# A change to a kernel

A Trainium2 kernel in Tile for eight cores. Each change is traced through the code before it is run; then its result is given, and at the end why.

## The inputs

From the reference program:

~~~python
D_MODEL = 1024
BATCH = 1
SEQ = 512
DEPTH = 2
CTX_LEN = 256
GRID_W = 64
N_MIXERS = 2
N_CONV_LAYERS = (DEPTH + 1) // 2
N_RET_LAYERS = DEPTH // 2
CONV_WIDTH = 31
RET_HEADS = 4
RET_DK = D_MODEL // RET_HEADS
RET_DV = D_MODEL // RET_HEADS
RET_QK = RET_HEADS * RET_DK
RET_V = RET_HEADS * RET_DV
RET_IN = 2 * RET_QK + 3 * RET_V
RET_CHUNK = 128
FFN_DIM = ((8 * D_MODEL // 3 + 127) // 128) * 128
FFN_CONV_WIDTH = 3
ROPE_BASE = 10000.0
NORM_EPS = 1e-6
GN_EPS = 1e-5
kernel_name = "hybrid_conformer_retention_dit"
_drawn_inputs = setup_float32
def setup_float32(seed: int = 0) -> dict:
    key = jax.random.key(0)
    ks = jax.random.split(key, 32)
    f32 = jnp.float32
    d, f = D_MODEL, FFN_DIM
    na, nb = N_CONV_LAYERS, N_RET_LAYERS
    def nrm(k, shape, scale):
        return jax.random.normal(k, shape, f32) * scale
    base_decay = jnp.asarray(np.log(-np.log(1.0 - 2.0 ** (-5.0 - np.arange(RET_HEADS)))), dtype=f32)
    return {
        "x": nrm(ks[0], (BATCH, SEQ, d), 1.0),
        "c": nrm(ks[1], (BATCH, d), 1.0),
        "ctx": nrm(ks[2], (BATCH, CTX_LEN, d), 1.0),
        "c_ctx": nrm(ks[3], (d,), 1.0),
        "ada_w": nrm(ks[4], (DEPTH, d, 6 * d), 0.5 * d ** -0.5),
        "ada_b": nrm(ks[5], (DEPTH, 6 * d), 0.01),
        "norm1_g": 1.0 + nrm(ks[6], (DEPTH, d), 0.02),
        "norm2_g": 1.0 + nrm(ks[7], (DEPTH, d), 0.02),
        "conv_pw1_w": nrm(ks[8], (na, d, 2 * d), d ** -0.5),
        "conv_pw1_b": nrm(ks[9], (na, 2 * d), 0.01),
        "conv_dw_w": nrm(ks[10], (na, CONV_WIDTH, d), CONV_WIDTH ** -0.5),
        "conv_dw_b": nrm(ks[11], (na, d), 0.01),
        "conv_ln_g": 1.0 + nrm(ks[12], (na, d), 0.02),
        "conv_ln_b": nrm(ks[13], (na, d), 0.01),
        "conv_pw2_w": nrm(ks[14], (na, d, d), d ** -0.5),
        "conv_pw2_b": nrm(ks[15], (na, d), 0.01),
        "ret_w_in": nrm(ks[16], (nb, d, RET_IN), d ** -0.5),
        "ret_w_out": nrm(ks[17], (nb, RET_V, d), RET_V ** -0.5),
        "ret_decay_f": base_decay[None, :] + nrm(ks[18], (nb, RET_HEADS), 0.01),
        "ret_decay_b": base_decay[None, :] + nrm(ks[19], (nb, RET_HEADS), 0.01),
        "ret_gn_f": 1.0 + nrm(ks[20], (nb, RET_V), 0.02),
        "ret_gn_b": 1.0 + nrm(ks[21], (nb, RET_V), 0.02),
        "ffn_w_in": nrm(ks[22], (DEPTH, d, 2 * f), d ** -0.5),
        "ffn_dw_w": nrm(ks[23], (DEPTH, FFN_CONV_WIDTH, f), FFN_CONV_WIDTH ** -0.5),
        "ffn_dw_b": nrm(ks[24], (DEPTH, f), 0.01),
        "ffn_w_out": nrm(ks[25], (DEPTH, f, d), f ** -0.5),
        "final_g": 1.0 + nrm(ks[26], (d,), 0.02),
    }
def setup_float32(seed=0):
    import zlib
    import numpy as np
    out = dict(_drawn_inputs(seed))
    spreads = {}
    factors = {'ada_b': 2.978,
     'norm1_g': 5.068,
     'norm2_g': 6.264,
     'conv_pw1_b': 8.0,
     'conv_dw_b': 8.0,
     'conv_ln_g': 8.0,
     'conv_ln_b': 8.0,
     'conv_pw2_b': 8.0,
     'ret_gn_f': 8.0,
     'ret_gn_b': 8.0,
     'ffn_dw_b': 8.0,
     'final_g': 2.792}
    for name, (base, spread) in spreads.items():
        noise = np.random.default_rng([zlib.crc32(name.encode()), seed]).standard_normal(out[name].shape)
        drawn = base * np.exp(spread * noise) if base else spread * noise
        out[name] = __import__('jax').numpy.asarray(drawn.astype(out[name].dtype))
    for name, factor in factors.items():
        out[name] = (out[name] * factor).astype(out[name].dtype)
    return out
def setup_inputs():
    return {k: jnp.asarray(v).astype(jnp.bfloat16) for k, v in setup_float32(0).items()}
~~~

## The kernel

This version passes the check below.

~~~python
import numpy as np
import concourse.bass as bass
from concourse import mybir
from concourse.libnrt import PhysicalAddress, get_dma_mask_from_physical
from concourse.kernels.custom_comms.subchip_allgather import plan
AX = ("core_a", "core_b", "hbm")
BF = mybir.dt.bfloat16
F32 = mybir.dt.float32
ACTF = mybir.ActivationFunctionType
OP = mybir.AluOpType
GROUPS = [list(range(8))]
NX, NC = 64, 32
NE = 448
TABW = NE + 512 + 4 + 4
def input_shard_spec():
    return {
        "x": (None, AX, None),
        "ctx": (None, AX, None),
        "conv_dw_w": (None, None, AX),
        "conv_dw_b": (None, AX),
        "ffn_dw_w": (None, None, AX),
        "ffn_dw_b": (None, AX),
    }
def _tables():
    import ml_dtypes
    bf = ml_dtypes.bfloat16
    ident = np.eye(128, dtype=np.float32)
    perm = np.zeros((128, 128), np.float32)
    for m in range(64):
        perm[m + 64, m] = -1.0
        perm[m, m + 64] = 1.0
    t = np.arange(512)
    pos = [(t // 64).astype(np.float32), (t % 64).astype(np.float32)]
    fr = 10000.0 ** (-np.arange(64, dtype=np.float32) / 64.0)
    fr = np.concatenate([fr, fr])[:, None]
    ib = np.concatenate([ident, perm], axis=1).astype(bf)
    rope = np.zeros((2, 128, 2048), np.float32)
    tab = np.zeros((8, 128, TABW), np.float32)
    j = np.arange(128)
    n = np.arange(NE)
    for s in range(2):
        tq = (64 * np.arange(8)[:, None] + 32 * s + np.arange(32)[None, :]).reshape(-1)
        rope[s, :, 0:512] = np.cos(fr * pos[s])
        rope[s, :, 512:1024] = np.sin(fr * pos[s])
        for d in range(2):
            rope[s, :, 1024 + 256 * d:1280 + 256 * d] = np.cos(fr * pos[d][tq])
            rope[s, :, 1536 + 256 * d:1792 + 256 * d] = np.sin(fr * pos[d][tq])
        for c in range(s, 8, 2):
            tab[c, :, :NE] = (64 * (n // 32 - 6) + 32 * s + n % 32)[None, :] - j[:, None]
            tab[c, :, NE:NE + 256] = tq + 1.0
            tab[c, :, NE + 256:NE + 512] = 512.0 - tq
            for q in range(2):
                tab[c, :, NE + 512 + q] = 255.0 - (j + 128 * q)
                tab[c, :, NE + 514 + q] = j + 128 * q
            tab[c, :, NE + 516 + c // 2] = 1.0
    return ib, rope.astype(bf), tab
def kernel(tc, ins, outs):
    nc = tc.nc
    ib_np, rope_np, tab_np = _tables()
    ib_d = nc.inline_tensor(ib_np, name="ibt")
    rope_d = nc.inline_tensor(rope_np, name="ropet")
    tab_d = nc.inline_tensor(tab_np, name="tabt")
    from contextlib import ExitStack
    with ExitStack() as es:
        cp = es.enter_context(tc.sbuf_pool(name="cst", bufs=1))
        wk = es.enter_context(tc.sbuf_pool(name="wrk", bufs=2))
        pp = es.enter_context(tc.psum_pool(name="psum", bufs=6))
        pq = es.enter_context(tc.psum_pool(name="psumq", bufs=2))
        with tc.manual_schedule(engines={mybir.EngineType.SP, mybir.EngineType.PE, mybir.EngineType.Activation, mybir.EngineType.DVE}):
            _body(tc, nc, ins, outs, cp, wk, pp, pq, ib_d, rope_d, tab_d)
def _body(tc, nc, ins, outs, cp, wk, pp, pq, ib_d, rope_d, tab_d):
    sy, ac, ve, gp, te = nc.sync, nc.scalar, nc.vector, nc.gpsimd, nc.tensor
    SHARE = {"adaB": "g5", "ada1": "g5", "fin1": "g5", "fin0": "g1", "hq": "g1", "adaA": "g2", "rope": "g2",
             "pw2": "g3", "rout": "g3", "rin": "g4", "oall": "g4", "diag": "g6", "pT": "g6",
             "pw1": "g7", "sg": "g7", "xrow": "g8", "orow": "g8", "tab": "g9", "ya": "g9"}
    for _b in range(2):
        for _f in range(3):
            SHARE[f"act1{_b}{_f}"] = f"act0{_b}{_f}"
            SHARE[f"aa1{_b}{_f}"] = f"aa0{_b}{_f}"
    def T(shape, dt, name):
        return cp.tile(list(shape), dt, name=name, tag=SHARE.get(name, name), bufs=1)
    def W(shape, dt, tag, bufs=1):
        return wk.tile(list(shape), dt, name=tag, tag=tag, bufs=bufs)
    def PS(shape, dt=F32):
        return pp.tile(list(shape), dt, name="ps", tag="ps")
    def PQ(shape, dt=F32):
        return pq.tile(list(shape), dt, name="pq", tag="pq")
    def xchg(dst, src, pat, mode="repeat"):
        with tc.collective(replica_groups=GROUPS, shared_outs=[dst], sems=1) as cc:
            (recv,) = cc.sems
            inc = cc.remote_dma_broadcast_einops(dst, src, remote_sem=recv, **{mode: pat})
            cc.wait_inc(recv, inc, acquire=[dst])
    def pair_x(dst, src):
        with tc.collective(replica_groups=GROUPS, shared_outs=[dst], sems=2) as cc:
            passed = cc.remote_sem_update_broadcast(cc.sems[1]).ins
            for arm in tc.SwitchCoreId([mybir.EngineType.Pool], n=128):
                me = arm.pa.phys
                (other,) = [w.dst for w in plan(2, 0)[me].writes if w.dst != me]
                pa = PhysicalAddress.from_phys(other)
                cc.remote_dma(dst, src, remote_sem=cc.sems[0], pid=pa.pnc, routing_id=pa.rid,
                              dma_engine_mask=get_dma_mask_from_physical(me, other))
            cc.wait_inc(cc.sems[0], 16, acquire=[dst])
            cc.wait_inc(cc.sems[1], passed.remote_sem_inc(), acquire=[dst])
    dum = T([1, 2], F32, "dum")
    ve.memset(dum[:], 1.0)
    def table(f):
        ac.activation(dum[:, 1:2], dum[:, 0:1], f)
    t2 = T([128, 128], BF, "t2")
    ve.memset(t2[:], 0.0)
    t2f = T([24, 128], BF, "t2f")
    ve.memset(t2f[:], 0.0)
    crow = T([16, 128], BF, "crow")
    ib = T([128, 256], BF, "ib")
    xrow = T([96, 1024], BF, "xrow")
    t1 = T([128, 128], BF, "t1")
    ac.dma_start(out=crow[0:8, :], in_=ins["c"][0, :].rearrange("(k f) -> k f", f=128))
    ac.dma_start(out=ib[:], in_=ib_d[:, :])
    ac.dma_start(out=crow[8:16, :], in_=ins["c_ctx"][:].rearrange("(k f) -> k f", f=128))
    table(ACTF.Silu)
    ident = ib[:, 0:128]
    perm = ib[:, 128:256]
    pid = sy.partition_id()
    ada = ins["ada_w"]
    adaA = T([128, 8, 256], BF, "adaA")
    adv = ada.rearrange("l (k p) n -> l p k n", p=128)
    def split(dst, src, n):
        K = 8
        for a in range(0, K, K // n):
            sy.dma_start(out=dst[:, a:a + K // n], in_=src[:, a:a + K // n])
    gp.dma_start(out=xrow[0:64, :], in_=ins["x"][0])
    split(adaA, adv[0][:, :, bass.ds(pid * 256, 256)], 2)
    ac.dma_start(out=xrow[64:96, :], in_=ins["ctx"][0])
    gp.dma_start(out=t1[0:96, :], in_=ins["ada_b"].rearrange("l (t f) -> (l t) f", f=128))
    gp.dma_start(out=t1[96:112, :], in_=ins["norm1_g"].rearrange("l (t f) -> (l t) f", f=128))
    gp.dma_start(out=t1[112:128, :], in_=ins["norm2_g"].rearrange("l (t f) -> (l t) f", f=128))
    gp.dma_start(out=t2[35:66, :], in_=ins["conv_dw_w"][0])
    gp.dma_start(out=t2[34:35, :], in_=ins["conv_dw_b"][:, :])
    pw1 = T([128, 8, 2, 128], BF, "pw1")
    pw1v = ins["conv_pw1_w"][0].rearrange("(k p) (g n) -> p k g n", p=128, g=2)
    for a in range(0, 8, 4):
        for g in (1, 0):
            sy.dma_start(out=pw1[:, a:a + 4, g, :], in_=pw1v[:, a:a + 4, g, bass.ds(pid * 128, 128)])
    sy.dma_start(out=t2[32:34, :], in_=ins["conv_pw1_b"][0].rearrange("(g n) -> g n", g=2)[:, bass.ds(pid * 128, 128)])
    sy.dma_start(out=t2[0:8, :], in_=ins["final_g"][:].rearrange("(t f) -> t f", f=128))
    sy.dma_start(out=t2[8:16, :], in_=ins["conv_ln_g"][0].rearrange("(t f) -> t f", f=128))
    sy.dma_start(out=t2[16:24, :], in_=ins["conv_ln_b"][0].rearrange("(t f) -> t f", f=128))
    sy.dma_start(out=t2[24:32, :], in_=ins["conv_pw2_b"][0].rearrange("(t f) -> t f", f=128))
    def load_t2f():
        for ft in range(3):
            w = 128 if ft < 2 else 96
            sy.dma_start(out=t2f[6 * ft:6 * ft + 6, 0:w], in_=ins["ffn_dw_w"].rearrange("l t f -> (l t) f")[:, 128 * ft:128 * ft + w])
            sy.dma_start(out=t2f[18 + 2 * ft:20 + 2 * ft, 0:w], in_=ins["ffn_dw_b"][:, 128 * ft:128 * ft + w])
    gt = T([1, 64], BF, "gt")
    ng = [0]
    def gate(ap):
        sy.dma_start(out=gt[0:1, 2 * ng[0]:2 * ng[0] + 2], in_=ap)
        ng[0] += 1
    pw2v = ins["conv_pw2_w"][0].rearrange("(k p) n -> p k n", p=128)
    def split2(dst, src):
        for a in range(8):
            for h in range(2):
                sy.dma_start(out=dst[:, a, 512 * h:512 * h + 512], in_=src[:, a, 512 * h:512 * h + 512])
    def load_fin(l):
        fin = T([128, 8, 2, 352], BF, f"fin{l}")
        v = ins["ffn_w_in"][l].rearrange("(k p) (g n) -> p k g n", p=128, g=2)
        for a in range(8):
            sy.dma_start(out=fin[:, a, :, :], in_=v[:, a, :, bass.ds(pid * 352, 352)])
        return fin
    def load_wout(l, fts, wo, rows=None):
        v = ins["ffn_w_out"][l].rearrange("(r f) n -> r f n", r=8)
        for ft in fts:
            m = 128 if ft < 2 else 96
            w = cp.tile([128, 8, 1024], BF, name=f"wout{l}_{ft}", tag=("woA", "woB", "g3")[ft], bufs=1)
            wo.append(w)
            load_wrows(l, ft, w, range(8) if rows is None else rows)
        return wo
    def load_wrows(l, ft, w, rows):
        m = 128 if ft < 2 else 96
        v = ins["ffn_w_out"][l].rearrange("(r f) n -> r f n", r=8)
        for r in rows:
            for h0, h1 in ((0, 512), (512, 1024)):
                sy.dma_start(out=w[0:m, r, h0:h1], in_=v[r, 128 * ft:128 * ft + m, h0:h1])
    ones = T([128, 128], BF, "ones")
    ve.memset(ones[:], 1.0 / 1024.0)
    ln16 = T([128, 1], F32, "ln16")
    ve.memset(ln16[:], -float(np.log(16.0)))
    ARS = ACTF.Abs_reciprocal_sqrt
    eps6 = T([128, 1], F32, "eps6")
    ve.memset(eps6[:], 1e-6)
    eps5 = T([128, 1], F32, "eps5")
    ve.memset(eps5[:], 1e-5)
    LT = [512, 256]
    NT = [NX, NC]
    ub = [T([128, LT[b] + 30], BF, f"u{b}") for b in range(2)]
    for b in range(2):
        ve.memset(ub[b][:, 0:15], 0.0)
        ve.memset(ub[b][:, LT[b] + 15:LT[b] + 30], 0.0)
    def bc2(ap, n):
        return ap.unsqueeze(2).to_broadcast([128, ap.shape[1], n])
    def bc1(ap, k):
        return ap.unsqueeze(1).to_broadcast([128, k, ap.shape[1]])
    csil = T([16, 128], BF, "csil")
    ac.activation(csil[:], crow[:], ACTF.Silu)
    table(ARS)
    pt = PQ([128, 128], BF)
    te.transpose(pt[:, 0:16], csil[:], ident[0:16, 0:16])
    cT = T([128, 2, 8], BF, "cT")
    ve.tensor_copy(cT[:], pt[:, 0:16].rearrange("p (a k) -> p a k", a=2))
    xT = [T([128, 8, NX], F32, "xTx"), T([128, 8, NC], F32, "xTc")]
    xp = []
    for half in range(2):
        pt = PS([128, 4, 96], BF)
        xp.append(pt)
        for q in range(4):
            k = 4 * half + q
            te.transpose(pt[:, q, :], xrow[:, 128 * k:128 * k + 128], ident[0:96, 0:96])
        ve.tensor_copy(xT[0][:, 4 * half:4 * half + 4, :], pt[:, :, 0:64])
    def mods_mm(aw, ntile):
        pm = PQ([128, ntile, 2])
        for k in range(8):
            for i in range(ntile):
                te.matmul(pm[:, i, :], aw[:, k, 128 * i:128 * i + 128], cT[:, :, k],
                          start=(i == 0 and k == 0), stop=(i == ntile - 1 and k == 7), skip_group_check=True)
        return pm
    def mods_x(pm, ntile, name):
        mm = T([128, ntile * 2], F32, name + "m")
        ve.tensor_copy(mm[:], pm[:].rearrange("p a b -> p (a b)"))
        ma = T([128, 8, ntile * 2], F32, name)
        xchg(ma[:], mm[:], "R p f -> S p R f")
        return ma
    def sq_half(b, h):
        n = NT[b]
        sq = W([128, 4, n], BF, f"sq{b}", 2)
        ac.activation(sq[:], xT[b][:, 4 * h:4 * h + 4], ACTF.Square)
        return sq
    def rms_mm(b, sqs):
        pm = PQ([128, NT[b]])
        for k in range(8):
            te.matmul(pm[:], ones[:], sqs[k // 4][:, k % 4, :], start=(k == 0), stop=(k == 7))
        return pm
    def rms_rs(b, pm):
        rs = W([128, NT[b]], F32, f"rs{b}")
        ac.activation(rs[:], pm[:], ARS, bias=eps6[:])
        return rs
    pmA = mods_mm(adaA, 2)
    modA = mods_x(pmA, 2, "modA")
    sq0 = [[sq_half(0, h) for h in range(2)]]
    for half in range(2):
        ve.tensor_copy(xT[1][:, 4 * half:4 * half + 4, :], xp[half][:, :, 64:96])
    sq0.append([sq_half(1, h) for h in range(2)])
    pm0 = [rms_mm(b, sq0[b]) for b in range(2)]
    rs0 = [rms_rs(b, pm0[b]) for b in range(2)]
    table(ACTF.Tanh)
    pt = PQ([128, 128], BF)
    te.transpose(pt[:], t1[:], ident)
    P1 = T([128, 128], F32, "P1")
    ve.tensor_copy(P1[:], pt[:])
    adab = [P1[:, 0:48], P1[:, 48:96]]
    n1g = [P1[:, 96:104], P1[:, 104:112]]
    n2g = [P1[:, 112:120], P1[:, 120:128]]
    def norm_mul(b, v):
        n = NT[b]
        t = W([128, 8, n], F32, f"nt{b}")
        for h in range(2):
            q = slice(4 * h, 4 * h + 4)
            ve.tensor_tensor(t[:, q], xT[b][:, q], v(q), OP.mult)
        return t
    def by_rs(b, rs):
        return lambda q: bc1(rs[:], 4)
    def by_A(b, A):
        return lambda q: bc2(A[:, q, b], NT[b])
    def gather(jobs, name):
        tiles = []
        for b, t, v, S, np_ in jobs:
            tiles.append(cp.tile([128, np_, 8 // np_, 8, NT[b]], BF, name=name + f"a{b}", tag=f"hall{b}", bufs=2))
        n_s = sum(jb[4] for jb in jobs)
        gets = []
        with tc.collective(replica_groups=GROUPS, shared_outs=[x[:] for x in tiles], sems=n_s) as cc:
            waits = []
            for (b, t, v, S, np_), ha in zip(jobs, tiles):
                n = NT[b]
                h = T([128, 8, n], BF, f"h{b}")
                w = 8 // np_
                for a in range(np_):
                    for hh_ in range(a * w // 4, (a * w + w) // 4):
                        q = slice(4 * hh_, 4 * hh_ + 4)
                        ve.tensor_tensor(t[:, q], t[:, q], v(q), OP.mult)
                        ve.tensor_tensor(h[:, q], t[:, q], bc2(S[:, q, b], n), OP.add)
                    sem = cc.sems[len(waits)]
                    inc = cc.remote_dma_broadcast_einops(ha[:, a], h[:, a * w:a * w + w], remote_sem=sem, repeat="R p k t -> S p k R t")
                    waits.append((sem, inc, ha[:, a]))
                gets.append(lambda k, ha=ha, w=w: ha[:, k // w, k % w])
            for sem, inc, ap in waits:
                cc.wait_inc(sem, inc, acquire=[ap])
        return gets
    t0 = [norm_mul(b, by_rs(b, rs0[b])) for b in range(2)]
    M0 = T([128, 48, 2], F32, "M0")
    A1 = [T([128, 8, 2], F32, f"A1_{l}") for l in range(2)]
    A2 = [T([128, 8, 2], F32, f"A2_{l}") for l in range(2)]
    ve.tensor_tensor(M0[:, 0:16, :], modA[:].rearrange("p r (i b) -> p (r i) b", b=2), bc2(adab[0][:, 0:16], 2), OP.add)
    ve.scalar_tensor_tensor(A1[0][:], M0[:, 8:16, :], 1.0, bc2(n1g[0], 2), OP.add, OP.mult)
    adaB = T([128, 8, 512], BF, "adaB")
    hA = gather([(b, t0[b], by_A(b, A1[0]), M0[:, 0:8, :], 2 - b) for b in range(2)], "n1_0")
    gate(hA[1](0)[0:1, 0, 0:2])
    split(adaB, adv[0][:, :, bass.ds(pid * 512 + 2048, 512)], 8)
    load_t2f()
    pw2 = T([128, 8, 1024], BF, "pw2")
    split2(pw2, pw2v)
    fin0 = load_fin(0)
    pt = PQ([128, 128], BF)
    te.transpose(pt[:], t2[:], ident)
    P2 = T([128, 128], F32, "P2")
    ve.tensor_copy(P2[:], pt[:])
    fing, lng, lnb, pw2b = P2[:, 0:8], P2[:, 8:16], P2[:, 16:24], P2[:, 24:32]
    pw1ba, pw1bg, dwb, dww = P2[:, 32:33], P2[:, 33:34], P2[:, 34:35], P2[:, 35:66]
    hbg = T([128, 1], F32, "hbg")
    ve.tensor_scalar(hbg[:], pw1bg, 0.5, None, OP.mult)
    diag = T([128, 31, 128], BF, "diag")
    for j in range(31):
        ve.tensor_scalar(diag[:, j, :], ident, dww[:, j:j + 1], None, OP.mult)
    def pw1f(b):
        n = LT[b]
        pg = PS([128, n])
        pa = PS([128, n])
        for hf in range(2):
            for g, p in ((1, pg), (0, pa)):
                for k in range(4 * hf, 4 * hf + 4):
                    te.matmul(p[:], pw1[:, k, g, :], hA[b](k), start=(k == 0), stop=(k == 7), skip_group_check=True)
        th = W([128, n], F32, f"xa{b}")
        ac.activation(th[:], pg[:], ACTF.Tanh, bias=hbg[:], scale=0.5)
        a2 = W([128, n], F32, f"nt{b}")
        ve.tensor_scalar(a2[:], pa[:], pw1ba, 0.5, OP.add, OP.mult)
        ve.scalar_tensor_tensor(ub[b][:, 15:15 + n], th[:], 1.0, a2[:], OP.add, OP.mult)
    pcs = {}
    def dwf(b, j0, j1):
        n = LT[b]
        if j0 == 0:
            pcs[b] = PS([128, n])
        for j in range(j0, j1):
            te.matmul(pcs[b][:], diag[:, j, :], ub[b][:, j:j + n], start=(j == 0), stop=(j == 30))
    def dwx(b):
        n = LT[b]
        u2 = T([128, n], BF, f"u2{b}")
        ve.tensor_scalar(u2[:], pcs[b][:], dwb, None, OP.add)
        uu = T([128, 8, NT[b]], BF, f"ua{b}")
        xchg(uu[:], u2[:], "R p (S t) -> S p R t", "rearrange")
        return uu
    def ln_mm(b, v):
        n = NT[b]
        pm = PQ([128, 2, n])
        sq = W([128, 8, n], BF, f"lsq{b}")
        ac.activation(sq[:], v[:], ACTF.Square)
        for k in range(8):
            te.matmul(pm[:, 0, :], ones[:], v[:, k, :], start=(k == 0), stop=False, skip_group_check=True)
        for k in range(8):
            te.matmul(pm[:, 1, :], ones[:], sq[:, k, :], start=False, stop=(k == 7), skip_group_check=True)
        m2 = W([128, n], F32, f"m2{b}")
        ac.activation(m2[:], pm[:, 0, :], ACTF.Square)
        return pm, m2
    def ln_a(b, v, pm, m2):
        n = NT[b]
        t = W([128, 8, n], F32, f"nt{b}")
        var = W([128, n], F32, f"var{b}")
        ve.tensor_tensor(var[:], pm[:, 1, :], m2[:], OP.subtract)
        ve.tensor_scalar(var[:], var[:], 0.0, None, OP.max)
        rs = W([128, n], F32, f"rs{b}")
        ac.activation(rs[:], var[:], ARS, bias=eps6[:])
        ve.tensor_tensor(t[:], v[:], bc1(pm[:, 0, :], 8), OP.subtract)
        ve.tensor_tensor(t[:], t[:], bc2(lng, n), OP.mult)
        return t, rs
    def ln_b(b, t, rs):
        n = NT[b]
        s = W([128, 8, n], BF, f"sl{b}")
        table(ACTF.Silu)
        for h in range(2):
            q = slice(4 * h, 4 * h + 4)
            ve.tensor_tensor(t[:, q], t[:, q], bc1(rs[:], 4), OP.mult)
            ve.tensor_tensor(t[:, q], t[:, q], bc2(lnb[:, q], n), OP.add)
            ac.activation(s[:, q], t[:, q], ACTF.Silu)
        return s
    def resid(b, po, M, off):
        for d in range(8):
            ve.scalar_tensor_tensor(xT[b][:, d, :], po[d // 4][:, d % 4, :], M[:, off + d, b:b + 1], xT[b][:, d, :], OP.mult, OP.add)
    def proj(b, s, w):
        n = NT[b]
        po = [PS([128, 4, n]) for _ in range(2)]
        for h in range(2):
            for d in range(8):
                for k in range(4 * h, 4 * h + 4):
                    te.matmul(po[d // 4][:, d % 4, :], w[:, k, 128 * d:128 * d + 128], s[:, k, :],
                              start=(h == 0 and d % 4 == 0 and k == 0), stop=(h == 1 and d % 4 == 3 and k == 7), skip_group_check=True)
        return po
    def projc(s, w):
        po = PQ([128, 8, NC])
        for d in range(8):
            for k in range(8):
                te.matmul(po[:, d, :], w[:, k, 128 * d:128 * d + 128], s[:, k, :],
                          start=(d == 0 and k == 0), stop=(d == 7 and k == 7), skip_group_check=True)
        return po
    def residc(po, M, off):
        for d in range(8):
            ve.scalar_tensor_tensor(xT[1][:, d, :], po[:, d, :], M[:, off + d, 1:2], xT[1][:, d, :], OP.mult, OP.add)
    pw1f(0)
    pw1f(1)
    pmB = mods_mm(adaB, 4)
    modB = mods_x(pmB, 4, "modB")
    table(ARS)
    ada1 = T([128, 8, 768], BF, "ada1")
    split(ada1, adv[1][:, :, bass.ds(pid * 768, 768)], 8)
    dwf(0, 0, 31)
    ve.tensor_tensor(M0[:, 16:48, :], modB[:].rearrange("p r (i b) -> p (r i) b", b=2), bc2(adab[0][:, 16:48], 2), OP.add)
    ve.scalar_tensor_tensor(A2[0][:], M0[:, 32:40, :], 1.0, bc2(n2g[0], 2), OP.add, OP.mult)
    for b in range(2):
        gb = W([128, 8], F32, "gb")
        ve.tensor_tensor(gb[:], M0[:, 16:24, b], pw2b, OP.mult)
        ve.tensor_tensor(xT[b][:], xT[b][:], bc2(gb[:], NT[b]), OP.add)
    pt = PQ([128, 128], BF)
    te.transpose(pt[:, 0:24], t2f[:], ident[0:24, 0:24])
    P3 = T([128, 24], F32, "P3")
    ve.tensor_copy(P3[:], pt[:, 0:24])
    ua0 = dwx(0)
    gate(ua0[0:1, 0, 0:2])
    tab = T([128, TABW], F32, "tab")
    for a in range(0, 128, 32):
        sy.dma_start(out=tab[a:a + 32, :], in_=tab_d[bass.ds(pid, 1), a:a + 32, :].rearrange("o p w -> (o p) w"))
    hh = pid // 2
    ss = pid % 2
    dec = T([128, 2, 4], BF, "dec")
    sy.dma_start(out=dec[:, 0, :], in_=ins["ret_decay_f"][0:1, :].partition_broadcast(128))
    sy.dma_start(out=dec[:, 1, :], in_=ins["ret_decay_b"][0:1, :].partition_broadcast(128))
    gnb = T([128, 2, 256], BF, "gnb")
    for r, nm in enumerate(("ret_gn_f", "ret_gn_b")):
        sy.dma_start(out=gnb[:, r, 0:128], in_=ins[nm][0:1, bass.ds(pid * 128, 128)].partition_broadcast(128))
        sy.dma_start(out=gnb[:, r, 128:256], in_=ins[nm][0:1, bass.ds(hh * 256 + 128 - ss * 128, 128)].partition_broadcast(128))
    dwf(1, 0, 17)
    st0 = ln_mm(0, ua0)
    lt0 = ln_a(0, ua0, *st0)
    dwf(1, 17, 31)
    s0 = ln_b(0, *lt0)
    ua1 = dwx(1)
    po = proj(0, s0, pw2)
    table(ARS)
    resid(0, po, M0, 16)
    sqs = [sq_half(0, h) for h in range(2)]
    t = norm_mul(0, by_A(0, A2[0]))
    pm = rms_mm(0, sqs)
    rs = rms_rs(0, pm)
    st1 = ln_mm(1, ua1)
    (hF0,) = gather([(0, t, by_rs(0, rs), M0[:, 24:32, :], 2)], "n2_0")
    lt1 = ln_a(1, ua1, *st1)
    s1 = ln_b(1, *lt1)
    lgs = T([128, 2], F32, "lgs")
    tm = T([128, 2, 4], F32, "tm8")
    ve.tensor_tensor(tm[:], dec[:], bc1(tab[:, NE + 516:NE + 520], 2), OP.mult)
    ve.tensor_reduce(lgs[:], tm[:], mybir.AxisListType.X, OP.add)
    lg = T([128, 2], F32, "lg")
    ac.activation(lg[:], lgs[:], ACTF.Exp)
    ve.tensor_scalar(lg[:], lg[:], -1.0, None, OP.mult)
    msk = T([128, 2, NE], BF, "msk")
    xi = T([128, 2, 256], BF, "xi")
    zet = T([128, 2, 2], F32, "zet")
    for dr in range(2):
        ec = W([128, 512], F32, "ft00", 2)
        ve.tensor_scalar(ec[:, 0:NE], tab[:, 0:NE], 1.0 if dr == 0 else -1.0, 0.0, OP.mult, OP.max)
        ex = W([128, 512], F32, "xa0")
        ac.activation(ex[:, 0:NE], ec[:, 0:NE], ACTF.Exp, scale=lg[:, dr:dr + 1], bias=ln16[:])
        ve.scalar_tensor_tensor(msk[:, dr, :], tab[:, 0:NE], 0.0, ex[:, 0:NE], OP.is_ge if dr == 0 else OP.is_le, OP.mult)
        ac.activation(xi[:, dr, :], tab[:, NE + 256 * dr:NE + 256 * dr + 256], ACTF.Exp, scale=lg[:, dr:dr + 1], bias=ln16[:])
        ac.activation(zet[:, dr, :], tab[:, NE + 512 + 2 * dr:NE + 514 + 2 * dr], ACTF.Exp, scale=lg[:, dr:dr + 1])
    M1 = T([128, 48, 2], F32, "M1")
    def fdw(l, tap, ft):
        return P3[:, 6 * ft + 3 * l + tap:6 * ft + 3 * l + tap + 1]
    def fdb(l, ft):
        return P3[:, 18 + 2 * ft + l:18 + 2 * ft + l + 1]
    def ffn1_ps(b):
        if b == 0:
            return [[PS([128, 512]) for g in range(2)] for ft in range(3)]
        ps = [PS([128, 2, 256]) for ft in range(3)]
        return [[p[:, g, :] for g in range(2)] for p in ps]
    def ffn1_mm(b, ha, fin, P, hf, fts=(0, 1, 2)):
        for ft in fts:
            m = 128 if ft < 2 else 96
            for g in (1, 0):
                for k in range(4 * hf, 4 * hf + 4):
                    te.matmul(P[ft][g][0:m, :], fin[:, k, g, 128 * ft:128 * ft + m], ha(k), start=(k == 0 and (b == 0 or g == 1)), stop=(k == 7 and (b == 0 or g == 0)), skip_group_check=True)
    def ffn1_ev(l, b, P):
        n = LT[b]
        res = []
        for ft in range(3):
            m = 128 if ft < 2 else 96
            pu, pg = P[ft]
            t0 = W([128, n], F32, f"ft0{b}", 2)
            ac.activation(t0[0:m, :], pg[0:m, :], ACTF.Identity, scale=fdw(l, 1, ft)[0:m, :], bias=fdb(l, ft)[0:m, :])
            ve.scalar_tensor_tensor(t0[0:m, 1:n], pg[0:m, 0:n - 1], fdw(l, 0, ft)[0:m, :], t0[0:m, 1:n], OP.mult, OP.add)
            ve.scalar_tensor_tensor(t0[0:m, 0:n - 1], pg[0:m, 1:n], fdw(l, 2, ft)[0:m, :], t0[0:m, 0:n - 1], OP.mult, OP.add)
            sg = W([128, n], BF, f"fsg{b}", 2)
            ac.activation(sg[0:m, :], t0[0:m, :], ACTF.Silu)
            a = T([128, n], BF, f"act{l}{b}{ft}")
            ve.tensor_tensor(a[0:m, :], sg[0:m, :], pu[0:m, :], OP.mult)
            aa = T([128, 8, NT[b]], BF, f"aa{l}{b}{ft}")
            xchg(aa[0:m], a[0:m, :], "R p (S t) -> S p R t", "rearrange")
            res.append(aa)
        return res
    def ffn2_ps(b):
        return [PS([128, 4, NT[b]]) for _ in range(2)]
    def ffn2_mm(aa, wo, po, fts):
        for ft in fts:
            m = 128 if ft < 2 else 96
            for d in range(8):
                for r in range(8):
                    te.matmul(po[d // 4][:, d % 4, :], wo[ft][0:m, r, 128 * d:128 * d + 128], aa[ft][0:m, r, :],
                              start=(ft == 0 and d % 4 == 0 and r == 0), stop=(ft == 2 and d % 4 == 3 and r == 7),
                              skip_group_check=True)
    gate(hF0(7)[0:1, 0, 0:2])
    wout0 = load_wout(0, (0, 1, 2), [])
    rin = T([128, 8, 1024], BF, "rin")
    rv = ins["ret_w_in"][0].rearrange("(k p) n -> p k n", p=128)
    for g in range(2):
        split(rin[:, :, 256 + 128 * g:384 + 128 * g], rv[:, :, bass.ds(pid * 128 + 1024 * (1 + g), 128)], 4)
    for g, o in ((0, 0), (3, 512), (4, 768)):
        split(rin[:, :, o:o + 256], rv[:, :, bass.ds(hh * 256 + 1024 * g, 256)], 4)
    rope = T([128, 2048], BF, "rope")
    for a in range(4):
        sy.dma_start(out=rope[:, 512 * a:512 * a + 512], in_=rope_d[bass.ds(ss, 1), :, 512 * a:512 * a + 512].rearrange("o p w -> (o p) w"))
    P = ffn1_ps(0)
    ffn1_mm(0, hF0, fin0, P, 0)
    po = projc(s1, pw2)
    table(ARS)
    residc(po, M0, 16)
    sqs = [sq_half(1, h) for h in range(2)]
    t = norm_mul(1, by_A(1, A2[0]))
    ffn1_mm(0, hF0, fin0, P, 1, (0,))
    pm = rms_mm(1, sqs)
    rs = rms_rs(1, pm)
    table(ACTF.Silu)
    (hF1,) = gather([(1, t, by_rs(1, rs), M0[:, 24:32, :], 1)], "n2_0")
    ffn1_mm(0, hF0, fin0, P, 1, (1, 2))
    aF0 = ffn1_ev(0, 0, P)
    pmC = mods_mm(ada1, 6)
    modC = mods_x(pmC, 6, "modC")
    P = ffn1_ps(1)
    ffn1_mm(1, hF1, fin0, P, 0)
    ffn1_mm(1, hF1, fin0, P, 1)
    aF1 = ffn1_ev(0, 1, P)
    ve.tensor_tensor(M1[:], modC[:].rearrange("p r (i b) -> p (r i) b", b=2), bc2(adab[1], 2), OP.add)
    ve.scalar_tensor_tensor(A1[1][:], M1[:, 8:16, :], 1.0, bc2(n1g[1], 2), OP.add, OP.mult)
    ve.scalar_tensor_tensor(A2[1][:], M1[:, 32:40, :], 1.0, bc2(n2g[1], 2), OP.add, OP.mult)
    table(ARS)
    po = ffn2_ps(0)
    ffn2_mm(aF0, wout0, po, (0, 1, 2))
    resid(0, po, M0, 40)
    sqs = [sq_half(0, h) for h in range(2)]
    t = norm_mul(0, by_A(0, A1[1]))
    po = ffn2_ps(1)
    ffn2_mm(aF1, wout0, po, (0, 1))
    pm = rms_mm(0, sqs)
    rs = rms_rs(0, pm)
    fin1 = load_fin(1)
    (hx,) = gather([(0, t, by_rs(0, rs), M1[:, 0:8, :], 2)], "n1_1")
    ffn2_mm(aF1, wout0, po, (2,))
    resid(1, po, M0, 40)
    sqs = [sq_half(1, h) for h in range(2)]
    t = norm_mul(1, by_A(1, A1[1]))
    sv = nc.vector.partition_id() % 2
    sa = nc.scalar.partition_id() % 2
    hq = T([128, 8, 256], BF, "hq")
    pk = PS([128, 512])
    pvv = PS([128, 4, 128])
    pq_ = PS([128, 2, 256])
    pg_ = [PS([128, 512]) for _ in range(2)]
    def r_k(hf):
        for k in range(4 * hf, 4 * hf + 4):
            te.matmul(pk[:], rin[:, k, 256:384], hx(k), start=(k == 0), stop=(k == 7), skip_group_check=True)
    def r_v(hf):
        for t in range(4):
            for k in range(4 * hf, 4 * hf + 4):
                te.matmul(pvv[:, t, :], hx(k)[:, 2 * t:2 * t + 2, :].rearrange("p r t -> p (r t)"), rin[:, k, 384:512],
                          start=(t == 0 and k == 0), stop=(t == 3 and k == 7), skip_group_check=True)
    def r_q(hf):
        for d in range(2):
            for k in range(4 * hf, 4 * hf + 4):
                te.matmul(pq_[:, d, :], rin[:, k, 128 * d:128 * d + 128], hq[:, k, :],
                          start=(d == 0 and k == 0), stop=(d == 1 and k == 7), skip_group_check=True)
    def r_g(hf, ts):
        for t in ts:
            for k in range(4 * hf, 4 * hf + 4):
                te.matmul(pg_[t][:], hq[:, k, 128 * t:128 * t + 128], rin[:, k, 512:1024], start=(k == 0), stop=(k == 7), skip_group_check=True)
    def r_hq(a):
        for k in range(4 * a, 4 * a + 4):
            ve.tensor_copy(hq[:, k, :].rearrange("p (r w) -> p r w", r=8), hx(k)[:, :, bass.ds(sv * 32, 32)])
    r_k(0)
    pm = rms_mm(1, sqs)
    rs = rms_rs(1, pm)
    table(ACTF.Silu)
    (hc,) = gather([(1, t, by_rs(1, rs), M1[:, 0:8, :], 1)], "n1_1")
    gate(hx(7)[0:1, 0, 0:2])
    gate(hc(0)[0:1, 0, 0:2])
    rout = T([128, 8, 1024], BF, "rout")
    split2(rout, ins["ret_w_out"][0].rearrange("(k p) n -> p k n", p=128))
    wout1 = load_wout(1, (0,), [])
    r_v(0)
    r_k(1)
    r_hq(0)
    kv = T([128, 2, 1536], BF, "kv")
    kco = W([128, 512], BF, "qcos", 2)
    ksi = W([128, 512], BF, "qsin", 2)
    ve.tensor_tensor(kco[:], pk[:], rope[:, 0:512], OP.mult)
    ve.tensor_tensor(ksi[:], pk[:], rope[:, 512:1024], OP.mult)
    r_hq(1)
    r_v(1)
    ac.activation(kv[:, 0, 512:1024], pvv[:].rearrange("p t v -> p (t v)"), ACTF.Copy)
    pc = PS([128, 2, 256])
    for q in range(2):
        for k in range(8):
            te.matmul(pc[:, q, :], hc(k)[:, 4 * q:4 * q + 4, :].rearrange("p r t -> p (r t)"), rin[:, k, 256:512],
                      start=(q == 0 and k == 0), stop=(q == 1 and k == 7), skip_group_check=True)
    pk2 = PS([128, 512])
    te.matmul(pk2[:], ident, kco[:], start=True, stop=False)
    te.matmul(pk2[:], perm, ksi[:], start=False, stop=True)
    ac.activation(kv[:, 0, 1024:1536], pc[:].rearrange("p q v -> p (q v)"), ACTF.Copy)
    ac.activation(kv[:, 0, 0:512], pk2[:], ACTF.Copy)
    pair_x(kv[:, 1, :], kv[:, 0, :])
    r_q(0)
    r_q(1)
    qco = W([128, 512], BF, "qcos", 2)
    qsi = W([128, 512], BF, "qsin", 2)
    pq2 = pq_[:].rearrange("p d t -> p (d t)")
    ve.tensor_tensor(qco[:], pq2, rope[:, 1024:1536], OP.mult)
    ve.tensor_tensor(qsi[:], pq2, rope[:, 1536:2048], OP.mult)
    r_g(0, (0,))
    r_g(1, (0,))
    pr = PS([128, 2, 256])
    prf = pr[:].rearrange("p d t -> p (d t)")
    te.matmul(prf, ident, qco[:], start=True, stop=False)
    te.matmul(prf, perm, qsi[:], start=False, stop=True)
    qT = T([128, 2, 256], BF, "qT")
    ac.activation(qT[:, 0:1, :], pr[:, bass.ds(sa, 1), :], ACTF.Copy)
    ac.activation(qT[:, 1:2, :], pr[:, bass.ds(1 - sa, 1), :], ACTF.Copy)
    r_g(0, (1,))
    r_g(1, (1,))
    qx = T([128, 2, 2, 256], BF, "qx")
    for dr in range(2):
        ve.tensor_tensor(qx[:, dr], qT[:], bc1(xi[:, dr, :], 2), OP.mult)
    sg = T([128, 2, 2, 256], F32, "sg")
    gsls = []
    for t in range(2):
        gv = pg_[t][:].rearrange("p (r d v) -> p r d v", r=2, d=2)
        gsl = W([128, 512], F32, ("xa0", "ft00")[t], (1, 2)[t])[:].rearrange("p (r d v) -> p r d v", r=2, d=2)
        ac.activation(gsl[:, :, 0:1, :], gv[:, :, bass.ds(sa, 1), :], ACTF.Silu)
        ac.activation(gsl[:, :, 1:2, :], gv[:, :, bass.ds(1 - sa, 1), :], ACTF.Silu)
        gsls.append(gsl)
    def mk_sg(t):
        ve.tensor_tensor(sg[:, t], gsls[t].rearrange("p r i v -> p r (i v)"), gnb[:], OP.mult)
    mk_sg(0)
    pT = T([128, 2, 4, 256], BF, "pT")
    for t in range(0, 4, 2):
        p = PS([128, 2, 256])
        for i in range(2):
            for j in range(2):
                te.matmul(p[:, j, :], kv[:, i, 128 * (t + j):128 * (t + j) + 128], qT[:, i, :],
                          start=(j == 0 and i == 0), stop=(j == 1 and i == 1), skip_group_check=True)
        for j in range(2):
            w0 = (6 - 2 * (t + j)) * 32
            ve.tensor_tensor(pT[:, :, t + j, :], bc1(p[:, j, :], 2), msk[:, :, w0:w0 + 256], OP.mult)
    mk_sg(1)
    kz = T([128, 2, 2, 2, 128], BF, "kz")
    for dr in range(2):
        for q in range(2):
            ve.tensor_scalar(kz[:, dr, q], kv[:, :, 1024 + 256 * q:1152 + 256 * q], zet[:, dr, q:q + 1], None, OP.mult)
    yS = T([128, 2, 256], BF, "yS")
    ps_o = [PS([128, 2, 256]) for _ in range(2)]
    def o_j(t):
        for j in range(4):
            for dr in range(2):
                te.matmul(ps_o[t][:, dr, :], pT[:, dr, j, 128 * t:128 * t + 128], kv[:, :, 512 + 128 * j:640 + 128 * j],
                          start=(dr == 0 and j == 0), stop=False, skip_group_check=True)
    def o_c(t):
        for dr in range(2):
            for i in range(2):
                te.matmul(ps_o[t][:, dr, :], qx[:, dr, i, 128 * t:128 * t + 128], st[:, dr, i, :],
                          start=False, stop=(dr == 1 and i == 1), skip_group_check=True)
    o_j(0)
    st = T([128, 2, 2, 256], BF, "st")
    for dr in range(2):
        p = PS([128, 2, 256])
        for i in range(2):
            for q in range(2):
                te.matmul(p[:, i, :], kz[:, dr, q, i, :], kv[:, :, 1152 + 256 * q:1280 + 256 * q],
                          start=(i == 0 and q == 0), stop=(i == 1 and q == 1), skip_group_check=True)
        ac.activation(st[:, dr], p[:], ACTF.Copy)
    table(ARS)
    o_j(1)
    o_c(0)
    o_c(1)
    mvs = []
    for t in range(2):
        mv = W([128, 2, 2], F32, "mv", 2)
        bs = [W([128, 6], F32, "bs", 4) for _ in range(2)]
        for dr in range(2):
            ve.bn_stats(bs[dr][:], ps_o[t][:, dr, :])
        for dr in range(2):
            ve.bn_aggr(mv[:, dr, :], bs[dr][:])
        rsg = W([128, 2], F32, "rsg", 2)
        ac.activation(rsg[:], mv[:, :, 1], ARS, bias=eps5[:])
        for dr in range(2):
            ac.activation(sg[:, t, dr], sg[:, t, dr], ACTF.Copy, scale=rsg[:, dr:dr + 1])
        mvs.append(mv)
    for t in range(2):
        y = W([128, 2, 256], BF, "yb16", 2)
        for dr in range(2):
            ve.scalar_tensor_tensor(y[:, dr], ps_o[t][:, dr, :], mvs[t][:, dr, 0:1], sg[:, t, dr], OP.subtract, OP.mult)
        pt = PQ([128, 2, 128])
        for i in range(2):
            for dr in range(2):
                te.matmul(pt[:, i, :], y[:, dr, 128 * i:128 * i + 128], ident, start=(i == 0 and dr == 0),
                          stop=(i == 1 and dr == 1), skip_group_check=True)
        ac.activation(yS[:, :, 128 * t:128 * t + 128], pt[:], ACTF.Copy)
    ya = T([128, 8, 2, 32], BF, "ya")
    xchg(ya[:], yS[:], "R p i (S t) -> S p R i t", "rearrange")
    gate(ya[0:1, 0, 0, 0:2])
    wout1 = load_wout(1, (1,), wout1, range(4))
    yT = T([128, 4, 2, 2, 32], BF, "yT")
    yav = ya[:].rearrange("p (h s) i t -> p h s i t", s=2)
    ve.tensor_copy(yT[:, :, :, 0, :], yav[:, :, 0])
    ac.activation(yT[:, :, 0, 1, :], yav[:, :, 1, 1], ACTF.Copy)
    ve.tensor_copy(yT[:, :, 1, 1, :], yav[:, :, 1, 0])
    po = proj(0, yT[:].rearrange("p h d s t -> p (h d) (s t)"), rout)
    resid(0, po, M1, 16)
    table(ARS)
    sqs = [sq_half(0, h) for h in range(2)]
    t = norm_mul(0, by_A(0, A2[1]))
    pm = rms_mm(0, sqs)
    rs = rms_rs(0, pm)
    table(ACTF.Silu)
    (hL,) = gather([(0, t, by_rs(0, rs), M1[:, 24:32, :], 2)], "n2_1")
    gate(hL(7)[0:1, 0, 0:2])
    load_wrows(1, 1, wout1[1], range(4, 8))
    wout1 = load_wout(1, (2,), wout1)
    P = ffn1_ps(0)
    ffn1_mm(0, hL, fin1, P, 0)
    ffn1_mm(0, hL, fin1, P, 1)
    aL = ffn1_ev(1, 0, P)
    table(ARS)
    po = ffn2_ps(0)
    ffn2_mm(aL, wout1, po, (0, 1, 2))
    resid(0, po, M1, 40)
    sqs = [sq_half(0, h) for h in range(2)]
    xg = W([128, 8, 64], F32, "xa0")
    ve.tensor_tensor(xg[:], xT[0][:], bc2(fing, 64), OP.mult)
    pm = rms_mm(0, sqs)
    rs = rms_rs(0, pm)
    yb = T([128, 8, 64], BF, "yb")
    orow = T([64, 1024], BF, "orow")
    oall = T([64, 2, 8, 512], BF, "oall")
    ov = outs[0][0].rearrange("(r p) f -> p r f", p=64)
    with tc.collective(replica_groups=GROUPS, shared_outs=[oall[:]], sems=2) as cc:
        inc = []
        for half in range(2):
            q = slice(4 * half, 4 * half + 4)
            f = slice(512 * half, 512 * half + 512)
            ve.tensor_tensor(yb[:, q], xg[:, q], bc1(rs[:], 4), OP.mult)
            pt = PQ([64, 4, 128], BF)
            for i in range(4):
                te.transpose(pt[:, i, :], yb[:, 4 * half + i, :], ident)
            ac.activation(orow[:, f], pt[:].rearrange("p q f -> p (q f)"), ACTF.Copy)
            inc.append(cc.remote_dma_broadcast_einops(oall[:, half], orow[:, f], remote_sem=cc.sems[half], repeat="R p f -> S p R f"))
        for half in range(2):
            cc.wait_inc(cc.sems[half], inc[half], acquire=[oall[:, half]])
    for half in range(2):
        f = slice(512 * half, 512 * half + 512)
        (sy if half == 0 else ac).dma_start(out=ov[:, :, f], in_=oall[:, half])
~~~

## The check

Each version is built for the chip and then run in the instruction-level simulator with its race detector on. The run must end, and the outputs must be finite and agree with the reference within bounds. A version can fail by a data race, a semaphore race, a deadlock, NaN or inf, wrong values, a read of memory that it has not written, or a refusal by the build. The simulator fills memory that was never written with NaN and refuses most reads of bytes that still belong to an earlier tile. Tile gives a tile its slot at its first write; tiles of one tag take their slots in the order in which the code first writes them, while other ready work may be reordered; a deadlock over slots is found when the kernel is built.

## Change 1, to the kernel above

~~~diff
--- before.py
+++ after.py
@@ -365,18 +365,23 @@
         ve.tensor_scalar(var[:], var[:], 0.0, None, OP.max)
         rs = W([128, n], F32, f"rs{b}")
         ac.activation(rs[:], var[:], ARS, bias=eps6[:])
-        ve.tensor_tensor(t[:], v[:], bc1(pm[:, 0, :], 8), OP.subtract)
-        ve.tensor_tensor(t[:], t[:], bc2(lng, n), OP.mult)
+        for h in range(2):
+            q = slice(4 * h, 4 * h + 4)
+            ve.tensor_tensor(t[:, q], v[:, q], bc1(pm[:, 0, :], 4), OP.subtract)
         return t, rs
     def ln_b(b, t, rs):
         n = NT[b]
         s = W([128, 8, n], BF, f"sl{b}")
         table(ACTF.Silu)
-        for h in range(2):
-            q = slice(4 * h, 4 * h + 4)
-            ve.tensor_tensor(t[:, q], t[:, q], bc1(rs[:], 4), OP.mult)
-            ve.tensor_tensor(t[:, q], t[:, q], bc2(lnb[:, q], n), OP.add)
-            ac.activation(s[:, q], t[:, q], ACTF.Silu)
+        q = slice(0, 4)
+        ve.tensor_tensor(t[:, q], t[:, q], bc1(rs[:], 4), OP.mult)
+        ve.tensor_tensor(t[:, q], t[:, q], bc2(lng[:, q], n), OP.mult)
+        ve.tensor_tensor(t[:, q], t[:, q], bc2(lnb[:, q], n), OP.add)
+        q = slice(4, 8)
+        ve.tensor_tensor(t[:, q], t[:, q], bc1(rs[:], 4), OP.mult)
+        ac.activation(s[:, 0:4], t[:, 0:4], ACTF.Silu)
+        for k in range(4, 8):
+            ac.activation(s[:, k], t[:, k], ACTF.Silu, scale=lng[:, k:k + 1], bias=lnb[:, k:k + 1])
         return s
     def resid(b, po, M, off):
         for d in range(8):
@@ -384,12 +389,59 @@
     def proj(b, s, w):
         n = NT[b]
         po = [PS([128, 4, n]) for _ in range(2)]
-        for h in range(2):
-            for d in range(8):
-                for k in range(4 * h, 4 * h + 4):
-                    te.matmul(po[d // 4][:, d % 4, :], w[:, k, 128 * d:128 * d + 128], s[:, k, :],
-                              start=(h == 0 and d % 4 == 0 and k == 0), stop=(h == 1 and d % 4 == 3 and k == 7), skip_group_check=True)
+        for g in range(2):
+            for h in range(2):
+                for d in range(4 * g, 4 * g + 4):
+                    for k in range(4 * h, 4 * h + 4):
+                        te.matmul(po[g][:, d % 4, :], w[:, k, 128 * d:128 * d + 128], s[:, k, :],
+                                  start=(h == 0 and d % 4 == 0 and k == 0), stop=(h == 1 and d % 4 == 3 and k == 7), skip_group_check=True)
         return po
+    def pre_ffn(l, M):
+        xA = W([128, 8, 64], F32, "nt0")
+        ve.tensor_tensor(xA[:], xT[0][:], bc2(A2[l][:, :, 0], 64), OP.mult)
+        MA = W([128, 8], F32, "MA")
+        ve.tensor_tensor(MA[:], M[:, 16:24, 0], A2[l][:, :, 0], OP.mult)
+        Sb = W([128, 8], BF, "Sb")
+        ve.tensor_copy(Sb[:], M[:, 24:32, 0])
+        wsum = W([128, 3], F32, "wsum")
+        ve.tensor_reduce(wsum[:], P3[:, 0:18].rearrange("p (f l t) -> p f l t", l=2, t=3)[:, :, l, :], mybir.AxisListType.X, OP.add)
+        return xA, MA, Sb, wsum
+    def ws_mm(fin, Sb):
+        pw = PQ([128, 6])
+        for ft in range(3):
+            m = 128 if ft < 2 else 96
+            for g in range(2):
+                i = 2 * ft + g
+                for k in range(8):
+                    te.matmul(pw[0:m, i:i + 1], fin[:, k, g, 128 * ft:128 * ft + m], Sb[:, k:k + 1],
+                              start=(i == 0 and k == 0), stop=(i == 5 and k == 7), skip_group_check=True)
+        return pw
+    def gather_x(l, po, M, pre, fin, name):
+        xA, MA, Sb, wsum = pre
+        ha = cp.tile([128, 2, 4, 8, 64], BF, name=name + "a0", tag="hall0", bufs=2)
+        ra = W([128, 8, 64], F32, "ra")
+        with tc.collective(replica_groups=GROUPS, shared_outs=[ha[:], ra[:]], sems=3) as cc:
+            h = T([128, 8, 64], BF, "h0")
+            inc = []
+            for a in range(2):
+                for d in range(4 * a, 4 * a + 4):
+                    ve.scalar_tensor_tensor(h[:, d], po[a][:, d % 4, :], MA[:, d:d + 1], xA[:, d], OP.mult, OP.add)
+                inc.append(cc.remote_dma_broadcast_einops(ha[:, a], h[:, 4 * a:4 * a + 4], remote_sem=cc.sems[a], repeat="R p k t -> S p k R t"))
+            resid(0, po, M, 16)
+            sqs = [sq_half(0, h_) for h_ in range(2)]
+            pw = ws_mm(fin, Sb)
+            pm = rms_mm(0, sqs)
+            rs = rms_rs(0, pm)
+            inc.append(cc.remote_dma_broadcast_einops(ra[:], rs[:], remote_sem=cc.sems[2], repeat="R p t -> S p R t"))
+            for a in range(2):
+                cc.wait_inc(cc.sems[a], inc[a], acquire=[ha[:, a]])
+            cc.wait_inc(cc.sems[2], inc[2], acquire=[ra[:]])
+        wsb = W([128, 6], F32, "wsb")
+        ve.tensor_copy(wsb[:], pw[:])
+        cb = W([128, 3], F32, "cb")
+        ve.tensor_tensor(cb[:], wsum[:], wsb[:, 1:6:2], OP.mult)
+        ve.tensor_tensor(cb[:], cb[:], P3[:, 18 + l:24:2], OP.add)
+        return (lambda k: ha[:, k // 4, k % 4]), (ra, wsb, cb)
     def projc(s, w):
         po = PQ([128, 8, NC])
         for d in range(8):
@@ -402,12 +454,13 @@
             ve.scalar_tensor_tensor(xT[1][:, d, :], po[:, d, :], M[:, off + d, 1:2], xT[1][:, d, :], OP.mult, OP.add)
     pw1f(0)
     pw1f(1)
-    pmB = mods_mm(adaB, 4)
-    modB = mods_x(pmB, 4, "modB")
     table(ARS)
     ada1 = T([128, 8, 768], BF, "ada1")
     split(ada1, adv[1][:, :, bass.ds(pid * 768, 768)], 8)
-    dwf(0, 0, 31)
+    dwf(0, 0, 12)
+    pmB = mods_mm(adaB, 4)
+    modB = mods_x(pmB, 4, "modB")
+    dwf(0, 12, 31)
     ve.tensor_tensor(M0[:, 16:48, :], modB[:].rearrange("p r (i b) -> p (r i) b", b=2), bc2(adab[0][:, 16:48], 2), OP.add)
     ve.scalar_tensor_tensor(A2[0][:], M0[:, 32:40, :], 1.0, bc2(n2g[0], 2), OP.add, OP.mult)
     for b in range(2):
@@ -438,15 +491,11 @@
     dwf(1, 17, 31)
     s0 = ln_b(0, *lt0)
     ua1 = dwx(1)
+    pre = pre_ffn(0, M0)
     po = proj(0, s0, pw2)
     table(ARS)
-    resid(0, po, M0, 16)
-    sqs = [sq_half(0, h) for h in range(2)]
-    t = norm_mul(0, by_A(0, A2[0]))
-    pm = rms_mm(0, sqs)
-    rs = rms_rs(0, pm)
+    hF0, fx0 = gather_x(0, po, M0, pre, fin0, "n2_0")
     st1 = ln_mm(1, ua1)
-    (hF0,) = gather([(0, t, by_rs(0, rs), M0[:, 24:32, :], 2)], "n2_0")
     lt1 = ln_a(1, ua1, *st1)
     s1 = ln_b(1, *lt1)
     lgs = T([128, 2], F32, "lgs")
@@ -501,6 +550,30 @@
             xchg(aa[0:m], a[0:m, :], "R p (S t) -> S p R t", "rearrange")
             res.append(aa)
         return res
+    def ffn1_evx(l, P, fx):
+        ra, wsb, cb = fx
+        raf = ra[:].rearrange("p r t -> p (r t)")
+        res = []
+        for ft in range(3):
+            m = 128 if ft < 2 else 96
+            pu, pg = P[ft]
+            gp_ = W([128, 514], F32, "gpad")
+            ve.tensor_scalar(gp_[0:m, 0:514:513], wsb[0:m, 2 * ft + 1:2 * ft + 2].to_broadcast([m, 2]), -1.0, None, OP.mult)
+            ve.tensor_tensor(gp_[0:m, 1:513], pg[0:m, :], raf[0:m, :], OP.mult)
+            t0 = W([128, 512], F32, "ft00", 2)
+            ac.activation(t0[0:m, :], gp_[0:m, 1:513], ACTF.Identity, scale=fdw(l, 1, ft)[0:m, :], bias=cb[0:m, ft:ft + 1])
+            ve.scalar_tensor_tensor(t0[0:m, :], gp_[0:m, 0:512], fdw(l, 0, ft)[0:m, :], t0[0:m, :], OP.mult, OP.add)
+            ve.scalar_tensor_tensor(t0[0:m, :], gp_[0:m, 2:514], fdw(l, 2, ft)[0:m, :], t0[0:m, :], OP.mult, OP.add)
+            sg = W([128, 512], BF, "fsg0", 2)
+            ac.activation(sg[0:m, :], t0[0:m, :], ACTF.Silu)
+            uu = W([128, 512], F32, "xa0")
+            ve.tensor_tensor(uu[0:m, :], pu[0:m, :], raf[0:m, :], OP.mult)
+            a = T([128, 512], BF, f"act{l}0{ft}")
+            ve.scalar_tensor_tensor(a[0:m, :], uu[0:m, :], wsb[0:m, 2 * ft:2 * ft + 1], sg[0:m, :], OP.add, OP.mult)
+            aa = T([128, 8, 64], BF, f"aa{l}0{ft}")
+            xchg(aa[0:m], a[0:m, :], "R p (S t) -> S p R t", "rearrange")
+            res.append(aa)
+        return res
     def ffn2_ps(b):
         return [PS([128, 4, NT[b]]) for _ in range(2)]
     def ffn2_mm(aa, wo, po, fts):
@@ -535,7 +608,7 @@
     table(ACTF.Silu)
     (hF1,) = gather([(1, t, by_rs(1, rs), M0[:, 24:32, :], 1)], "n2_0")
     ffn1_mm(0, hF0, fin0, P, 1, (1, 2))
-    aF0 = ffn1_ev(0, 0, P)
+    aF0 = ffn1_evx(0, P, fx0)
     pmC = mods_mm(ada1, 6)
     modC = mods_x(pmC, 6, "modC")
     P = ffn1_ps(1)
@@ -724,22 +797,18 @@
     ve.tensor_copy(yT[:, :, :, 0, :], yav[:, :, 0])
     ac.activation(yT[:, :, 0, 1, :], yav[:, :, 1, 1], ACTF.Copy)
     ve.tensor_copy(yT[:, :, 1, 1, :], yav[:, :, 1, 0])
+    pre = pre_ffn(1, M1)
     po = proj(0, yT[:].rearrange("p h d s t -> p (h d) (s t)"), rout)
-    resid(0, po, M1, 16)
     table(ARS)
-    sqs = [sq_half(0, h) for h in range(2)]
-    t = norm_mul(0, by_A(0, A2[1]))
-    pm = rms_mm(0, sqs)
-    rs = rms_rs(0, pm)
+    hL, fxL = gather_x(1, po, M1, pre, fin1, "n2_1")
     table(ACTF.Silu)
-    (hL,) = gather([(0, t, by_rs(0, rs), M1[:, 24:32, :], 2)], "n2_1")
     gate(hL(7)[0:1, 0, 0:2])
     load_wrows(1, 1, wout1[1], range(4, 8))
     wout1 = load_wout(1, (2,), wout1)
     P = ffn1_ps(0)
     ffn1_mm(0, hL, fin1, P, 0)
     ffn1_mm(0, hL, fin1, P, 1)
-    aL = ffn1_ev(1, 0, P)
+    aL = ffn1_evx(1, P, fxL)
     table(ARS)
     po = ffn2_ps(0)
     ffn2_mm(aL, wout1, po, (0, 1, 2))
~~~

### Trace

1. Hunks in order.
   - `ln_a`/`ln_b`: the `lng` multiply moves out of `ln_a`; channels 4..7 take `lng`/`lnb` as ScalarE scale and bias (tags nt0/nt1, sl0/sl1).
   - `proj`: the loop becomes g, h, d, k, so bank `po[0]` finishes before `po[1]`.
   - New `pre_ffn` (nt0, MA, Sb, wsum), `ws_mm` (a PQ tile [128, 6]), `gather_x` (hall0, ra, h0, three semaphores, wsb, cb).
   - `mods_mm(adaB)` moves behind `dwf(0, 0, 12)`, and so behind the `ada1` loads (tag g5).
   - `gather_x` replaces `gather` for batch 0 in both layers; `ffn1_evx` (gpad, ft00, fsg0, xa0) replaces `ffn1_ev`.

2. Does the layer norm still compute the same? Before: (v − mean)·lng·rs + lnb. Channels 0..3 now get the same factors in another order. Channels 4..7 get `t*rs` on DVE and then `scale=lng[:, k:k+1], bias=lnb[:, k:k+1]`. `lng` and `lnb` are slices of `P2`, F32 [128, 1] per column, so ACTIVATE's func(scale·in + bias) gives the same expression.

3. `proj` accumulation: for g = 0 the start is at h=0, d=0, k=0, and the last matmul is h=1, d=3, k=7. For g = 1, d=4 gives d%4 = 0, so the start falls on its first matmul and the stop on d=7, k=7. One `first_mm` per bank comes first, and columns first reached later find clear bits and overwrite. The sums are complete.

4. Could `ada1` overwrite `adaB`, or lock up? Both have tag g5 and bufs=1. `split(ada1, ...)` on SP now stands before `te.matmul(pm..., aw[:, k, ...])` on adaB. The slot is freed only after every accessor of adaB, so SP waits for PE to finish `mods_mm`. PE needs before that `pw1f`, `dwf(0, 0, 12)` and the adaB loads; all of their SP loads were issued earlier. Nothing PE needs there lies behind the blocked SP DMA: `diag` and `ub` come from DVE, and pw1 and adaB from earlier SP entries. No cycle exists.

5. Algebra of the deferred norm: `xA` = x·A2, `MA` = gate·A2, h = po·MA + xA = A2·(x + gate·po). The true input is h·rs + S, so a product W·h must be multiplied by the token's rs, and W·S added. `ra` collects rs as "R p t -> S p R t", flattened to r·64 + t, the token order of `ha`. `pw` column 2·ft + g holds W·S, with g=0 up and g=1 gate; `ffn1_evx` reads column 2·ft for up, and 1:6:2 for gate. These agree.

6. Conv edges: `gp_[0:m, 0:514:513]` writes elements 0 and 513 with −wsb. The bias `cb` = wsum·wsb + dwb adds wsb for all three taps, so a padded tap contributes zero. Elements 1..512 are written by the `raf` multiply. The reads 0:512, 1:513 and 2:514 are all covered. `P3[:, 18 + l:24:2]` gives columns 18+l, 20+l, 22+l, matching `fdb`.

7. Slots: xA takes nt0 after `ln_b` has read its t, and the next nt0 writer is the later `norm_mul(0, ...)`. PQ has two slots: in `gather_x`, `pw` and `pm` occupy both. `pm` is freed by `rms_rs`, and `pw` by the copy into wsb, before `ln_mm(1, ua1)` needs a slot. The operands of PSUM-reading DVE instructions include one PSUM tensor each.

8. Space. The constant pool, per partition: the weight tags woA, woB, g3, g4 4·16384 = 65536; g5 12288, g1 11264, g2 and g7 8192, g6 7936, g9 3872, g8 2048; hall 24576; act and aa 9216; kv 6144; the rest about 28700. That is about 179.8 thousand bytes. The old work tags come to about 27440. Together about 207250. Added: ra 2048, gpad 2056, the five small ones 96, about 4200. The total is near 211450 of about 212,800 (about 208 KiB), before rounding of small tiles. Tight, but it fits by this count; anything else the builder reserves is not printed.

9. Who writes every byte of `pw` before it is read? The writers are `te.matmul(pw[0:m, i:i+1], fin[:, k, g, 128 * ft:128 * ft + m], Sb[:, k:k + 1], ...)` with `m = 128 if ft < 2 else 96`.
   - ft=0: m=128, columns 0 and 1, partitions 0..127.
   - ft=1: m=128, columns 2 and 3, partitions 0..127.
   - ft=2: m=96, columns 4 and 5, partitions 0..95 only.
   
   The reader is `ve.tensor_copy(wsb[:], pw[:])`: 128 partitions by 6 columns. Partitions 96..127 of columns 4 and 5 (64 fp32 words) are read, and no instruction writes them under this tile.

10. Does anything close that? The `start` at i=0 covers four quadrants, but the Trainium skill's page on PSUM says `first_mm` clears bits, not data, and unwritten bytes keep the old data. The last three output quadrants matter too: an m=96 write touches quadrants 0..2, so quadrant 3 is left alone in columns 4 and 5. No memset of `pw` or of a PQ tile exists. The slot comes from tag "pq", whose two banks held earlier tiles such as the [128, 2, 64] of `ln_mm`, so bytes 16..23 of partitions 96..127 hold another tile's data. The old `ffn1_ev` sliced `0:m` everywhere; the new copy does not.

11. Do later uses matter? `cb` is computed over all partitions of wsb, yet `ffn1_evx` slices `cb[0:m, ...]` and `wsb[0:m, ...]`, so the stray values never reach a result. On values alone this would be harmless; the check refuses the read itself.

12. Remaining places: `ra` and both `ha` halves are listed in `shared_outs`, with one semaphore for each send and a wait with `acquire` for each. `ws_mm` reads `fin` over all k; fin0 and fin1 are loaded in full before. `Sb` is bf16 like the weights. No fault appears there.

13. Weighing: the `pw` read lies on every schedule and is first met in layer 0, in `gather_x`. The tight space total is only a possibility, as the count fits. The forecast is a refused read of PSUM bytes that `pw` never wrote.

Verdict before the run: it reads memory that it has not written, or goes out of bounds (chance of passing: 6 in 100).

### Result

The version read memory that it had not written, or went out of bounds.

~~~text
concourse.bass_interp.WorkerFailure: Worker process crashed during simulation: 1 (exit code 1), 2 (exit code 1), 3 (exit code 1), 4 (exit code 1), 5 (exit code 1), 6 (exit code 1), 7 (exit code 1), 8 (exit code 1)
Worker 1 raised RuntimeError: Attempt to read data for psum tensor pq_697 (id: 20) accessed memory that's potentially conflicting with
- pq_491 (line 87, id: 15)
(The other workers' errors are in this exception's `raised`, and on stderr.)
~~~

## Trying a fix

Steps 9 and 10 found it: pq_697 is `pw`, read whole by `ve.tensor_copy(wsb[:], pw[:])`, and pq_491 is an earlier tile from the same `PQ` helper. Copying only written parts needs `wsb` defined elsewhere, because `cb` reads column 5 on all partitions.

~~~diff
--- before.py
+++ after.py
@@ -438,5 +438,7 @@
             cc.wait_inc(cc.sems[2], inc[2], acquire=[ra[:]])
         wsb = W([128, 6], F32, "wsb")
-        ve.tensor_copy(wsb[:], pw[:])
+        ve.memset(wsb[:], 0.0)
+        ve.tensor_copy(wsb[:, 0:4], pw[:, 0:4])
+        ve.tensor_copy(wsb[0:96, 4:6], pw[0:96, 4:6])
         cb = W([128, 3], F32, "cb")
         ve.tensor_tensor(cb[:], wsum[:], wsb[:, 1:6:2], OP.mult)
~~~

The two copies read exactly the rectangles that the 128-row and 96-row matmuls write. The memset defines the last 32 partitions of columns 4 and 5 for the `cb` arithmetic, and later slices ignore them. No tile is added, so the space total stays. The remaining risk is a fault that the crash hid: a race on the new `ra` sends, or values outside the bounds from the bf16 rounding of the unnormalized `h`. The algebra holds, so passing is likely. Chance of passing: 87 in 100.

The patched version passed the check.

The patched version passed, so the narrowed reads satisfy the check, and no later fault stops the simulated run; it was not run on a chip. The patch cures the fault and gives up no part of the change, at the price of one `memset` and one more copy per `gather_x`. Slicing the `cb` arithmetic by rows would also avoid the undefined cells. No run without the `memset` is shown; without it the `cb` arithmetic would read cells of `wsb` that this tile never wrote.

## Why change 1 failed

The deciding rule, a refusal of bytes that still belong to an earlier tile, comes from the stated check and the message. Before the change, `ffn1_ev` read its PSUM tiles only through `[0:m]`, and no `pw` existed.

On a chip, by the Trainium skill's page on PSUM, unwritten bytes keep their old data. `ffn1_evx` uses `wsb` and `cb` of ft=2 only through `[0:m]`, so the stray values reach no result: only the checker objects.

The trace in hindsight. Step 9 decided it; steps 10 and 11 correctly added that nothing clears the cells and that the values are never used. Three slips, none of which bears on the forecast. In step 10, "The last three output quadrants matter too" should be the first three, since 96 rows cover quadrants 0..2, as the same sentence goes on to say. In step 5, the slice `1:6:2` is read by `gather_x` for `cb`, not by `ffn1_evx`, which reads column 2·ft + 1 for the padding; the column meanings given there are right. In step 1, `gather_x` replaces only the gathers ahead of the FFN: the batch 0 gathers `n1_0` and `n1_1` still use `gather`, and batch 1 still uses `ffn1_ev`.

The run of the patched version settles for the build and the simulator the space doubt of step 8 and the slot order of steps 4 and 7. It also bears out the algebra of steps 5 and 6 within the check's bounds, since that version changes only how `wsb` is filled. Which earlier tile `pq_491` was stays open; step 10 named `ln_mm` as an example only.

To carry over. When one PSUM tile collects columns from matmuls of different row counts, check that the evacuating copy reads no partition the shorter ones left unwritten, even if later code slices those rows away.
